# Two-layer transformer: pooling mixer, differential attention, gated feed-forward blocks

A Trainium2 kernel in Tile, and a series of changes to it. Each change is traced through the code, then its result is given.

The kernel carries 256 rows of width 2048 through a pooling mixer, a gated feed-forward, a differential attention layer and a second feed-forward. Weights stream through `wr` tiles in the order of `plan`, are split into high and low F32R parts in `wh` and `wl`, and `triple` issues three matmuls per product into six `mm` banks; `group_seven` forms a two-by-two block product from seven products. Activations live in 66 `hl` slots of 2 KiB per partition, while transposes and small products use two `ms` banks. Work of neighbouring phases waits as calls in the list `later`, and `run_later(pace)` issues some of them between weight pieces. Semaphores are generated from the order in which the code writes and reads tiles, so the place of a call in `later` decides what a reader finds and when a slot is released.

## The inputs

The reference program's inputs, by name, type and shape:

~~~text
x: float32 [1, 256, 2048]
norm_mix_pre: float32 [2, 2048]
norm_mix_post: float32 [2, 2048]
norm_ffn_pre: float32 [2, 2048]
norm_ffn_post: float32 [2, 2048]
w_pool: float32 [1, 4, 512, 512]
pool_scale: float32 [1, 2048]
kv_norm: float32 [2048]
w_kv: float32 [2048, 4096]
w_q: float32 [1, 2048, 2048]
lambda_q1: float32 [1, 128]
lambda_k1: float32 [1, 128]
lambda_q2: float32 [1, 128]
lambda_k2: float32 [1, 128]
subln_gain: float32 [1, 256]
w_o: float32 [1, 2048, 2048]
w_ffn_gate: float32 [2, 2048, 5632]
w_ffn_up: float32 [2, 2048, 5632]
w_ffn_down: float32 [2, 5632, 2048]
~~~

## The kernel

This version passes the check below. Parts that the changes do not touch are left out, as marked.

~~~python
import math
from contextlib import ExitStack
import numpy as np
import concourse.bass as bass
import concourse.tile as tile
from concourse import mybir
from concourse.masks import make_identity
from concourse._compat import with_exitstack
F32 = mybir.dt.float32
F32R = mybir.dt.float32r
I32 = mybir.dt.int32
AF = mybir.ActivationFunctionType
ALU = mybir.AluOpType
AX = mybir.AxisListType
PSUM = bass.MemoryType.PSUM
P = 128
D = 2048
S = 256
NT = D // P
DFF = 5632
FT = DFF // P
NH = 8
HD = 128
VD = 256
ROT = 32
CB = 512
KC = 2
AHEAD = 3
RAWS = 11
LEAD = 8
QT = 4
SETS = 4
SLOTS = 66
def seven(i):
    return True
HASTE = 200
WINDOWS = (2, 4, 8, 16)
EPS = 1e-6
SPAN = 144
LAMBDA_INIT = 0.8 - 0.6 * math.exp(-0.3 * 1)
SCALE = HD ** -0.5
MASKED = -1e30
LAM = 5 * NT + 2
NCOL = LAM + 4
RSQRT_SEED = float(0x5F3759DF)
@with_exitstack
def yoco_kernel(ctx: ExitStack, tc: tile.TileContext, ins, out):
    nc = tc.nc
    const = ctx.enter_context(tc.tile_pool(name="const", bufs=1))
    hlp = ctx.enter_context(tc.tile_pool(name="hlp", bufs=SLOTS))
    wp = ctx.enter_context(tc.tile_pool(name="wp", bufs=3))
    tmp = ctx.enter_context(tc.tile_pool(name="tmp", bufs=2))
    tiny = ctx.enter_context(tc.tile_pool(name="tiny", bufs=2))
    dram = ctx.enter_context(tc.tile_pool(name="dram", bufs=1, space=bass.MemoryType.DRAM))
    psm = ctx.enter_context(tc.tile_pool(name="psm", bufs=6, space=PSUM))
    pss = ctx.enter_context(tc.tile_pool(name="pss", bufs=2, space=PSUM))
    count = [0]
    def uid(s):
        count[0] += 1
        return f"{s}_{count[0]}"
    def slot(dtype=F32):
        return hlp.tile([P, 512], dtype, tag="hl", name=uid("hl"))
    def bank():
        return psm.tile([P, 512], F32, tag="mm", name=uid("mm"))
    def side():
        return pss.tile([P, 512], F32, tag="ms", name=uid("ms"))
    def half(tag="h", bufs=8):
        return tmp.tile([P, 256], F32, tag=tag, name=uid(tag), bufs=bufs)
    def small(n, tag, dtype=F32, bufs=2):
        return tiny.tile([P, n], dtype, tag=tag, name=uid(tag), bufs=bufs)
    xrow = [[slot() for _ in range(4)] for _ in range(2)]
    x_in = ins["x"][0]
    for c in range(4):
        for tb in range(2):
            (nc.sync, nc.scalar)[tb].dma_start(xrow[tb][c], x_in[tb * P:(tb + 1) * P, c * CB:(c + 1) * CB])
    band = []
    for i in range(2):
        band.append(slot()[:, :2 * (SPAN + 16)].rearrange("p (g u) -> p g u", g=2))
        nc.sync.dma_start(band[i], ins["band"][:, 2 * i:2 * i + 2, :])
    cols = const.tile([P, NCOL], F32, name="cols")
    nc.gpsimd.dma_start(cols, ins["cols"])
    ident = const.tile([P, P], F32, name="ident")
    make_identity(nc, ident)
    ones = const.tile([P, P], F32, name="ones")
    nc.gpsimd.memset(ones, 1.0)
    eps = const.tile([P, 1], F32, name="eps")
    nc.vector.memset(eps, EPS)
    mask = const.tile([P, 2 * P], F32, name="mask")
# ... lines 89 to 95 left out
    def piece(w, r, c0):
        pieces.append(w[r:r + KC * P, c0:c0 + CB].rearrange("(kt p) n -> p kt n", p=P))
        return len(pieces) - 1
    def plan_block(w, rows, c0):
        for r in range(0, rows, KC * P):
            plan.append(("split", piece(w, r, c0)))
    def plan_plain(w0, c0, w1, c1):
        for r in range(0, D, KC * P):
            for w, c in ((w0, c0), (w1, c1)):
                plan.append(("split", piece(w, r, c)))
    def plan_seven(w, c0, c1):
        half_rows = QT * P
        n = QT // KC
        key = len(pieces)
        def at(r0, c):
            return [piece(w, r0 + i * KC * P, c) for i in range(n)]
        order = {}
        b11, b12 = [], []
        for i in range(n):
            b11.append(piece(w, i * KC * P, c0))
            b12.append(piece(w, i * KC * P, c1))
        b22 = at(half_rows, c1)
        b21 = at(half_rows, c0)
        t1 = [("t1", key, i) for i in range(n)]
        early = [("sum", t1[i], b11[i], b12[i], True, False) for i in range(n)]
        early += [("sum", b12[i], b12[i], b22[i], False, False) for i in range(n)]
        place = len(plan)
        for i, e in enumerate(early):
            plan.insert(place - (len(early) - i) - 1, e) if place > 2 * len(early) else plan.append(e)
        t2 = [("sum", b11[i], t1[i], b22[i], False, False) for i in range(n)]
        t4 = [("sum", b21[i], b11[i], b21[i], False, True) for i in range(n)]
        body = []
        body += [("split", b11[i]) for i in range(n)]
        for i in range(n):
            body += [t2[i], ("split", b21[i])]
        body += [("split", b11[i]) for i in range(n)]
        for i in range(n):
            body += [t4[i], ("split", t1[i])]
        body += [("split", b12[i]) for i in range(n)]
        body += [("split", b22[i]) for i in range(n)]
        body += [("split", b21[i]) for i in range(n)]
        plan.extend(body)
        for r in range(2 * half_rows, D, KC * P):
            for c in (c0, c1):
                plan.append(("split", piece(w, r, c)))
    for g in range(4):
        plan_block(ins["w_pool"][0, g], CB, 0)
    LEFT = (FT - 4 * SETS) // KC
    ORDER = []
# ... lines 145 to 174 left out
    PAIRS = (DFF // CB - 1) // 2
    def plan_ffn(l):
        w_g, w_u = ins["w_ffn_gate"][l], ins["w_ffn_up"][l]
        plan_plain(w_g, 2 * PAIRS * CB, w_u, 2 * PAIRS * CB)
        for i in range(PAIRS):
            for n, w in enumerate((w_g, w_u)):
                if seven(2 * i + n):
                    plan_seven(w, 2 * i * CB, (2 * i + 1) * CB)
                else:
                    plan_plain(w, 2 * i * CB, w, (2 * i + 1) * CB)
        plan_down(ins["w_ffn_down"][l])
    plan_ffn(0)
    for c in (0, 2 * CB):
        plan_plain(ins["w_kv"], c, ins["w_kv"], c + CB)
    for c in (0, 2 * CB):
        plan_seven(ins["w_q"][0], c, c + CB)
    for b in range(4):
        plan_block(ins["w_kv"], D, D + b * CB)
    for b in range(4):
        plan_block(ins["w_o"][0], D, b * CB)
    plan_ffn(1)
    turns_of = {}
    for op in plan:
        for i in (op[1:2] if op[0] == "split" else op[2:4]):
            if isinstance(i, int):
                turns_of.setdefault(i, len(turns_of))
    by_turn = sorted(turns_of, key=turns_of.get)
    uses = {}
    for op in plan:
        for i in (op[1:2] if op[0] == "split" else op[1:4]):
            uses[i] = uses.get(i, 0) + 1
    ready = []
    loaded = [0]
    staged = [0]
    raws = {}
    def load_weights(upto):
        while loaded[0] < min(upto, len(by_turn)):
            i = by_turn[loaded[0]]
            raw = wp.tile([P, KC, CB], F32, tag="wr", name=uid("wr"), bufs=RAWS)
# ... lines 214 to 217 left out
    def behind(i, ins):
        if gate[i] is not None:
            tc.add_manual_dep(
                ins.ins, gate[i].ins.name,
                mybir.DependencyInfo(mybir.DependencyClass.NoSync, mybir.DependencyReason.DATA), reason="queue")
# ... lines 223 to 228 left out
    def stage_weights(upto):
        while len(ready) < upto and staged[0] < len(plan):
            op = plan[staged[0]]
            staged[0] += 1
            for i in (op[1:2] if op[0] == "split" else op[2:4]):
                if isinstance(i, int):
                    load_weights(turns_of[i] + 1)
            if op[0] == "sum":
                _, to, a, b, new, by_dma = op
                if new:
                    raws[to] = wp.tile([P, KC, CB], F32, tag="wr", name=uid("wr"), bufs=RAWS)
                dst, x0, x1 = taken(to), taken(a), taken(b)
                if by_dma:
                    nc.gpsimd.dma_start(dst, x0 if b == to else x1, accum_op=ALU.add)
                else:
                    behind(1, nc.vector.tensor_tensor(out=dst, in0=x0, in1=x1, op=ALU.add))
            else:
                src = taken(op[1])
                wh = wp.tile([P, KC, CB], F32R, tag="wh", name=uid("wh"), bufs=AHEAD + 1)
                wl = wp.tile([P, KC, CB], F32R, tag="wl", name=uid("wl"), bufs=AHEAD + 1)
                behind(0, nc.scalar.copy(wh, src))
                behind(1, nc.vector.tensor_tensor(out=wl, in0=src, in1=wh.bitcast(F32), op=ALU.subtract))
                ready.append((wh, wl))
            load_weights(loaded_for(staged[0]))
# ... lines 253 to 263 left out
    def take_weights():
        i = used[0]
        used[0] += 1
        got = ready[i]
        ready[i] = None
        return got
    def next_weights():
        stage_weights(used[0] + 1 + AHEAD)
        return take_weights()
    later = []
    def nothing():
        pass
    def run_later(n=1):
        for _ in range(min(n, len(later))):
            later.pop(0)()
# ... lines 279 to 283 left out
    def triple(ps, x, w, j, first, last):
        nc.tensor.matmul(ps, x[0], w[0][:, j, :], start=first, stop=False, skip_group_check=True)
        nc.tensor.matmul(ps, x[0], w[1][:, j, :], start=False, stop=False, skip_group_check=True)
        nc.tensor.matmul(ps, x[1], w[0][:, j, :], start=False, stop=last, skip_group_check=True)
    def group_plain(xs, feed=None, pace=lambda k0: 1, ahead=None):
        ps = [[bank() for _ in range(2)] for _ in range(2)]
        def product(tb, c, k0, w):
            for j in range(KC):
                k = k0 + j
                triple(ps[tb][c], parts(xs, k, tb), w, j, k == 0, k == NT - 1)
# ... lines 294 to 318 left out
        return [[lambda tb=tb, c=c: ps[tb][c] for c in range(2)] for tb in range(2)]
    def group_seven(xs, mix, pace=1):
        x, y = bank(), bank()
        z = v = None
        def product(ps, side_of, first, n=QT):
            for k0 in range(0, n, KC):
                w = next_weights()
                for j in range(KC):
                    triple(ps, side_of(k0 + j), w, j, first and k0 + j == 0, False)
                run_later(pace)
        def keep(ps):
            s = slot()
            with tc.high_priority(offset=HASTE):
                nc.scalar.copy(s, ps)
            return s
        def of(name):
            hi, lo = mix[name]
            return lambda k: (hi[:, k * P:(k + 1) * P], lo[:, k * P:(k + 1) * P])
        product(x, lambda k: parts(xs, k, 0), True)
        u1 = keep(x)
        product(y, lambda k: parts(xs, QT + k, 0), True)
        product(x, of("s2"), False)
        u2 = keep(x)
        z = bank()
        product(z, of("s1"), True)
        d = slot()
        with tc.high_priority(offset=HASTE):
            nc.vector.tensor_tensor(out=d, in0=z, in1=u2, op=ALU.subtract)
        product(x, of("s3"), False)
        u3 = keep(x)
        v = bank()
        product(v, of("s4"), True)
        product(x, lambda k: parts(xs, QT + k, 1), False)
        ps = [[y, v], [x, z]]
        for k0 in range(2 * QT, NT, KC):
            for c in range(2):
                w = next_weights()
                for tb in range(2):
                    for j in range(KC):
                        k = k0 + j
                        triple(ps[tb][c], parts(xs, k, tb), w, j, False, k == NT - 1)
                run_later(pace)
        def sum_of(ps, other, op):
            def get():
                s = slot()
                with tc.high_priority(offset=HASTE):
                    nc.vector.tensor_tensor(out=s, in0=ps, in1=other, op=op)
                return s
            return get
        return [
            [sum_of(y, u1, ALU.add), sum_of(v, d, ALU.add)],
            [lambda: x, sum_of(z, u3, ALU.subtract)],
        ]
    def block_r(xs, done, feed=None, tail=0, ps=None, k_from=0, pace=1, hold=None):
        fresh = ps is None
        if fresh:
            ps = [bank() for _ in range(2)]
        end = len(xs) - 1
        def product(tb, k0, w):
            for j in range(KC):
                k = k0 + j
                triple(ps[tb], parts(xs, k, tb), w, j, fresh and k == 0, k == end)
        tail *= KC
        for k0 in range(k_from, len(xs) - tail, KC):
            if feed is not None:
                feed(k0)
            w = next_weights()
            for tb in range(2):
                product(tb, k0, w)
            run_later(pace)
        if tail:
            k1 = len(xs) - tail
            ws = []
            stage_weights(used[0] + AHEAD + 1)
            for k0 in range(k1, len(xs), KC):
                if feed is not None:
                    feed(k0)
                ws.append(take_weights())
                product(0, k0, ws[-1])
            done(0, ps[0])
            rest = [lambda i=i, w=w: product(1, k1 + i * KC, w) for i, w in enumerate(ws)]
            rest.append(lambda: done(1, ps[1]))
            for i in range(len(ws) if hold is None else len(ws) - 1):
                rest.pop(0)()
                if i + 1 < len(ws):
                    stage_weights(used[0] + i + 1)
            if hold is None:
                rest.pop()()
            else:
                hold.extend(rest)
        else:
            for tb in range(2):
                done(tb, ps[tb])
    def split(dst, src, gain):
        hi, lo = dst[:, :S], dst[:, S:]
        if gain is None:
            i0 = nc.scalar.copy(hi, src)
            i1 = nc.vector.tensor_tensor(out=lo, in0=src, in1=hi.bitcast(F32), op=ALU.subtract)
        else:
            i0 = nc.scalar.mul(hi, src, gain)
            i1 = nc.vector.scalar_tensor_tensor(
                out=lo, in0=src, scalar=gain, in1=hi.bitcast(F32), op0=ALU.mult, op1=ALU.subtract)
        return i0, i1
    def rsqrt(src, scale, base=None, first=False):
        n = src.shape[1]
        a = small(n, "rs_a")
# ... lines 425 to 441 left out
    def gain_at(c0):
        return lambda k: cols[:, c0 + k:c0 + k + 1]
    mix_pre = [gain_at(0), gain_at(NT)]
    ffn_pre = [gain_at(2 * NT), gain_at(3 * NT)]
    kv_gain = gain_at(4 * NT)
    lam_p = small(2, "lam_p")
    for i in range(2):
        nc.vector.tensor_tensor(
            out=lam_p[:, i:i + 1], in0=cols[:, LAM + 2 * i:LAM + 2 * i + 1],
            in1=cols[:, LAM + 2 * i + 1:LAM + 2 * i + 2], op=ALU.mult)
    ps = side()
    nc.tensor.matmul(ps[:, 0:2], ones, lam_p, start=True, stop=True)
    lam_e = small(2, "lam_e")
    nc.scalar.activation(lam_e, ps[:, 0:2], AF.Exp)
    neg_lam = const.tile([P, 1], F32, name="neg_lam")
    nc.vector.tensor_tensor(out=neg_lam, in0=lam_e[:, 1:2], in1=lam_e[:, 0:1], op=ALU.subtract)
    nc.vector.tensor_scalar(out=neg_lam, in0=neg_lam, scalar1=-LAMBDA_INIT, scalar2=None, op0=ALU.add)
    idle = side()
    for _ in range(18):
        nc.tensor.matmul(idle[:, :P], ones, ident, start=True, stop=True)
    nc.scalar.activation(small(2, "warm"), lam_e, AF.Sqrt)
    subln = const.tile([P, 2], F32, name="subln")
    nc.vector.tensor_scalar(out=subln, in0=cols[:, 5 * NT:5 * NT + 2], scalar1=1.0 - LAMBDA_INIT, scalar2=None, op0=ALU.mult)
    def on_rows(v):
        rows = [None] * 4
        def load(c):
            if rows[c] is None:
                rows[c] = slot()
            nc.sync.dma_start(rows[c], v[c * CB:(c + 1) * CB].partition_broadcast(P))
        return rows, [lambda c=c: load(c) for c in range(4)]
    def mean_rsqrt(ss, first=False):
        ms = small(1, "ms")
        nc.vector.tensor_reduce(out=ms, in_=ss, axis=AX.X, op=ALU.add)
        return rsqrt(ms, 1.0 / D, None, first)
    def square(src, total):
        nc.scalar.activation(slot(), src, AF.Square, accum_out=total)
    def sums():
        return [small(4, "ss", bufs=4) for _ in range(2)]
# ... lines 480 to 508 left out
    def windows(k):
        g = k // 4
        ps = side()
        sl = slice((k % 4) * P, (k % 4 + 1) * P)
        nc.tensor.matmul(
            ps[:, :SPAN], xrow[0][g][:, sl], bs0[g], start=True, stop=False, skip_group_check=True)
        nc.tensor.matmul(
            ps[:, P:S], xrow[1][g][:, sl], bs1[g], start=False, stop=True, skip_group_check=True)
        ins = split(xs[k], ps[:, :S], mix_pre[0](k))
        if k == 1:
            gate[:] = ins
    def add(m, r, tb, c, sl=slice(0, CB)):
        return nc.vector.scalar_tensor_tensor(
            out=xrow[tb][c][:, sl], in0=m[tb][c][:, sl], scalar=r[tb],
            in1=xrow[tb][c][:, sl], op0=ALU.mult, op1=ALU.add)
    def residual(m, r, rest, gain, hold, keep=None, full=None):
        xs = [slot(F32R) for _ in range(NT)]
        done = [0]
        def ahead(tb):
            if tb:
                for sl in (slice(0, 256), slice(256, 512)):
                    add(m, r, 1, 0, sl)
            ps = side()
            at = slice(tb * P, (tb + 1) * P)
            for k in range(4):
                nc.tensor.transpose(
                    out=ps[:, k * P:(k + 1) * P], in_=xrow[tb][0][:, k * P:(k + 1) * P], identity=ident)
            def split_at(k):
                hi, lo = xs[k][:, at], xs[k][:, S + tb * P:S + (tb + 1) * P]
                src = ps[:, k * P:(k + 1) * P]
                i0 = nc.scalar.mul(hi, src, gain(k))
                i1 = nc.vector.scalar_tensor_tensor(
                    out=lo, in0=src, scalar=gain(k), in1=hi.bitcast(F32), op0=ALU.mult, op1=ALU.subtract)
                if k == 1:
                    gate[:] = [i0, i1]
            if tb == 0:
                hold.pop(0)()
            for k in range(2):
                split_at(k)
            between.append(lambda: [split_at(k) for k in range(2, 4)])
            if tb == 0:
                hold.pop()()
            else:
                between.pop()()
            if keep is not None:
                for i in range(2):
                    nc.vector.tensor_copy(
                        keep[i].rearrange("p (j t) -> p j t", j=2)[:, :, at],
                        ps[:, i * S:(i + 1) * S].rearrange("p (j t) -> p j t", j=2))
            for i in range(2 if full is not None else 0):
                if not tb:
                    full.append(slot())
                for j in range(2):
                    nc.scalar.mul(
                        full[i][:, j * S + tb * P:j * S + (tb + 1) * P],
                        ps[:, (2 * i + j) * P:(2 * i + j + 1) * P], gain(2 * i + j))
            if tb:
                behind(1, add(m, r, 0, 1))
                add(m, r, 1, 1)
                done[0] = 2
        def turn(i):
            ps = side()
            for j in range(2):
                k = 2 * i + j
                for tb in range(2):
                    nc.tensor.transpose(
                        out=ps[:, j * S + tb * P:j * S + (tb + 1) * P],
                        in_=xrow[tb][k // 4][:, (k % 4) * P:(k % 4 + 1) * P], identity=ident)
            for j in range(2):
                ins = split(xs[2 * i + j], ps[:, j * S:(j + 1) * S], gain(2 * i + j))
            if i == 0:
                gate[:] = ins
            if keep is not None:
                nc.vector.tensor_copy(keep[i], ps)
            if full is not None and i < QT:
                full.append(slot())
                for j in range(2):
                    nc.scalar.mul(full[i][:, j * S:(j + 1) * S], ps[:, j * S:(j + 1) * S], gain(2 * i + j))
        def feed(k0):
            while done[0] < min(NT // 2, k0 // 2 + 2):
                i = done[0]
                if i == 0:
                    add(m, r, 1, 0, slice(0, 128))
                    add(m, r, 1, 0, slice(128, 256))
                elif i == 1:
                    add(m, r, 1, 0, slice(256, 512))
                if i in (1, 3, 5):
                    c = (i + 1) // 2
                    behind(1, add(m, r, 0, c))
                    add(m, r, 1, c)
                turn(i)
                if i in (1, 2, 3) and rest:
                    behind(1, rest.pop(0)())
                done[0] += 1
        ss2 = sums()
        r_col = []
        def squares(c):
            for tb in range(2):
                square(xrow[tb][c], ss2[tb][:, c:c + 1])
        later[:0] = [nothing, nothing] + [f for c in range(4) for f in (lambda c=c: squares(c), nothing)] + [
            lambda: r_col.extend(mean_rsqrt(ss2[tb]) for tb in range(2)),
        ]
        return xs, feed, r_col, ahead
    between = []
    def project(blocks, gain_rows, scale_rows=None, feed=None, tail=2, ready=None, sets=None, pool=False, hold=None):
        m = [[None] * 4 for _ in range(2)]
        ss = sums()
        r = [None, None]
        base = [None, None]
        rest = []
        def finish(c, tb, ps):
            m[tb][c] = slot()
            src = ps
            if scale_rows is not None:
                src = m[tb][c]
                nc.vector.tensor_tensor(out=src, in0=ps, in1=scale_rows[c], op=ALU.mult)
            square(src, ss[tb][:, c:c + 1])
            if c == 3 and tb and between:
                between.pop()()
            if c == 2:
                base[tb] = small(1, "base")
                nc.vector.tensor_reduce(out=base[tb], in_=ss[tb][:, :3], axis=AX.X, op=ALU.add)
                nc.vector.tensor_scalar(
                    out=base[tb], in0=base[tb], scalar1=1.0 / D, scalar2=EPS, op0=ALU.mult, op1=ALU.add)
                nc.scalar.activation(small(1, "warm"), base[tb], AF.Sqrt)
            if c == 3:
                r[tb] = rsqrt(ss[tb][:, 3:], 1.0 / D, base[tb], True)
                rest.append(lambda: nc.vector.tensor_tensor(out=m[tb][c], in0=src, in1=gain_rows[c], op=ALU.mult))
                if ready is not None:
                    ready(tb, m, r, rest)
                elif tb == 0:
                    add(m, r, 0, 0)
            else:
                nc.vector.tensor_tensor(out=m[tb][c], in0=src, in1=gain_rows[c], op=ALU.mult)
        if pool:
            for c in range(2):
                block_r(blocks[c], lambda tb, ps: finish(c, tb, ps), lambda k0: feed(c, k0))
            ps = [[bank() for _ in range(2)] for _ in range(2)]
            stage_weights(used[0] + AHEAD + 1)
            ws = []
            def product(tb, c, k0, w):
                xs = blocks[c]
                for j in range(KC):
                    k = k0 + j
                    triple(ps[tb][c - 2], parts(xs, k, tb), w, j, k == 0, k == len(xs) - 1)
            for tb in range(2):
                for c in (2, 3):
                    for k0 in range(0, len(blocks[c]), KC):
                        if tb == 0:
                            feed(c, k0)
                            ws.append(take_weights())
                            product(tb, c, k0, ws[-1])
                        elif len(ws) == 1:
                            hold.append(lambda c=c, k0=k0, w=ws[0]: product(1, c, k0, w))
                        else:
                            product(tb, c, k0, ws.pop(0))
                            stage_weights(used[0] + 4 - len(ws))
                    if hold:
                        hold.append(lambda c=c: finish(c, 1, ps[1][c - 2]))
                    else:
                        finish(c, tb, ps[tb][c - 2])
            return m, r, rest
        if sets is None:
            for c in range(4):
                block_r(blocks[c], lambda tb, ps: finish(c, tb, ps), feed and (lambda k0: feed(c, k0)),
                        tail if c == 3 else 0, hold=hold)
            return m, r, rest
        hs, side_of, loads, midway = sets
        for c in (0, 2):
            loads[c]()
            banks = {}
            def at(name):
                fresh = name not in banks
                if fresh:
                    banks[name] = side() if name == "c" else bank()
                return banks[name], fresh
            home = {"b11": "a", "b21": "y", "t2": "b", "t1": "e", "t3": "c", "b22": "v", "t4": "w"}
            left = iter(range(4 * SETS, FT, KC))
            for step in ORDER:
                if step is None:
                    k0 = next(left)
                    feed(c, k0)
                    w = next_weights()
                    for tb in range(2):
# ... lines 693 to 703 left out
            def total(a, b, op):
                s = slot()
                with tc.high_priority(offset=HASTE):
                    nc.vector.tensor_tensor(out=s, in0=a, in1=b, op=op)
                return s
# ... lines 709 to 714 left out
            u2 = None
            loads[c + 1]()
            finish(c, 0, total(banks["y"], u1, ALU.add))
            finish(c, 1, total(banks["w"], u3, ALU.add))
            u1 = None
            ps = [banks["v"], banks["e"]]
            banks.clear()
            if c:
                midway()
            def done(tb, ps):
                finish(c + 1, tb, total(ps, (d, u3)[tb], (ALU.add, ALU.subtract)[tb]))
            block_r(hs, done, lambda k0: feed(c + 1, k0), tail if c else 0, ps, 4 * SETS, hold=hold)
        return m, r, rest
    fed = [0]
    def feed_windows(g, k0):
        if k0 == 0 and g < 3:
            loads[g + 1]()
            more[g + 1]()
        while fed[0] < min(NT, 4 * g + k0 + 4):
            windows(fed[0])
            fed[0] += 1
    hold = []
    m, r, rest = project([xs[4 * g:4 * g + 4] for g in range(4)], post_rows, scale_rows, feed_windows, pool=True, hold=hold)
    def mixes(full):
        n = QT // 2
        made = {}
        def total(name, a, b, op):
            out = made[name] = slot()
            o3 = out.rearrange("p (k t) -> p k t", k=QT)
            for i in range(n):
                nc.vector.tensor_tensor(out=o3[:, 2 * i:2 * i + 2, :], in0=a(i), in1=b(i), op=op)
        def block(half, tb):
            return lambda i: full[half * n + i].rearrange("p (k t) -> p k t", k=2)[:, :, tb * P:(tb + 1) * P]
        def sum_at(name):
            return lambda i: made[name].rearrange("p (k t) -> p k t", k=QT)[:, 2 * i:2 * i + 2, :]
        mix = {}
        def cut(name):
            hi, lo = slot(F32R), slot(F32R)
            nc.scalar.copy(hi, made[name])
            nc.vector.tensor_tensor(out=lo, in0=made[name], in1=hi.bitcast(F32), op=ALU.subtract)
            mix[name] = (hi, lo)
        steps = [
            lambda: total("s1", block(0, 1), block(1, 1), ALU.subtract),
            lambda: total("s2", sum_at("s1"), block(0, 0), ALU.subtract),
            lambda: cut("s2"),
            lambda: total("s4", sum_at("s2"), block(1, 0), ALU.add),
            lambda: cut("s1"),
            lambda: total("s3", block(0, 0), block(0, 1), ALU.subtract),
            lambda: cut("s4"),
            lambda: cut("s3"),
        ]
        return mix, steps
    def put_away():
        rest_at = dram.tile([S, D], F32, tag="rest", name=uid("rest"), bufs=2)
        for tb in range(2):
            for c in range(4):
                nc.gpsimd.dma_start(rest_at[tb * P:(tb + 1) * P, c * CB:(c + 1) * CB], xrow[tb][c])
                xrow[tb][c] = None
        def back():
            for c in range(4):
                for tb in range(2):
                    xrow[tb][c] = slot()
                    nc.gpsimd.dma_start(xrow[tb][c], rest_at[tb * P:(tb + 1) * P, c * CB:(c + 1) * CB])
        return back
    def hidden(xs, feed, r_col, full, ahead):
        ht = [None] * FT
        last = 2 * PAIRS
        back = []
        def turn_block(b, h):
            for i in range(2):
                def turn(i=i):
                    ps = side()
                    for j in range(2):
                        k = 2 * i + j
                        for tb in range(2):
                            nc.tensor.transpose(
                                out=ps[:, j * S + tb * P:j * S + (tb + 1) * P],
                                in_=h[tb][:, k * P:(k + 1) * P], identity=ident)
                    t = ht[4 * b + 2 * i] = slot()
                    nc.scalar.copy(t, ps)
                later.append(turn)
        def gated(src, tb):
            g = slot()
            nc.scalar.activation(g, src, AF.Silu, scale=r_col[tb])
            return g
# ... lines 800 to 808 left out
        def cut(hi, lo, src):
            nc.scalar.copy(hi, src)
            nc.vector.tensor_tensor(out=lo, in0=src, in1=hi.bitcast(F32), op=ALU.subtract)
# ... lines 812 to 838 left out
        def set_sums(i):
# ... lines 840 to 844 left out
            def half_of(t, n):
                return t[:, n * S:(n + 1) * S].rearrange("p (k t) -> p k t", k=2)
# ... lines 847 to 858 left out
            def half_pair(hi, lo, a, b):
                return lambda j: (hi[:, a + j * P:a + (j + 1) * P], lo[:, b + j * P:b + (j + 1) * P])
            made["t2"] = half_pair(hi23, lo23, 0, 0)
            made["t3"] = half_pair(hi23, lo23, S, S)
            made["b22"] = half_pair(both, both, 0, S)
        def side_of(c, i, name):
            if not c:
                if name == "b11":
# ... lines 867 to 874 left out
            return got
        def feed_hidden(c, k0):
            if not c:
                for k in range(k0, min(FT, k0 + 2 * KC), 2):
                    split_hidden(k)
        def ahead_of_down():
            set_blocks(0)
            split_hidden(4 * SETS)
# ... lines 883 to 889 left out
        for i in range(PAIRS):
            g = None
            for n in range(2):
                if i == PAIRS - 1 and n == 1:
                    later.extend([nothing] * 16 + [ahead_of_down])
                if seven(2 * i + n):
                    while len(mix) < 4:
                        run_later()
                    out = group_seven(xs, mix)
                else:
                    out = group_plain(xs)
# ... lines 901 to 905 left out
                else:
                    for c in range(2):
                        h = [times(out[tb][c](), g[tb][c], tb) for tb in range(2)]
                        turn_block(2 * i + c, h)
        while not back:
            run_later()
        return hs, side_of, feed_hidden, back[0]
    full = []
    xs, feed, r_col, ahead = residual(m, r, rest, ffn_pre[0], hold, full=full)
    hs, side_of, feed_hidden, back = hidden(xs, feed, r_col, full, ahead)
    xs = full = None
    post_rows, loads = on_rows(ins["norm_ffn_post"][0])
    hold = []
    m, r, rest = project(
        None, post_rows, feed=feed_hidden, tail=4, sets=(hs, side_of, loads, back), hold=hold)
    xt = [slot() for _ in range(NT // 2)]
    xs, feed, r_col, ahead = residual(m, r, rest, kv_gain, hold, xt)
    xq = [slot(F32R) for _ in range(NT)]
    full_q = []
    def part_of(k):
        return xt[k // 2][:, (k % 2) * S:(k % 2 + 1) * S]
    def fill(i):
        full_q.append(slot())
        for j in range(2):
            nc.scalar.mul(full_q[i][:, j * S:(j + 1) * S], part_of(2 * i + j), mix_pre[1](2 * i + j))
    rope = slot()[:, :4 * ROT].rearrange("p (b a d) -> p b a d", b=2, a=2)
    nc.scalar.dma_start(rope, ins["rope"].rearrange("(b p) a d -> p b a d", p=P))
    def rotated(src, tb):
        row = slot()
        nc.scalar.mul(row, src, r_col[tb])
        top = row.rearrange("p (h d) -> p h d", h=CB // HD)[:, :, :ROT]
        sw = half()[:, :CB // HD * ROT].rearrange("p (h d) -> p h d", h=CB // HD)
        n = ROT // 2
        for to, at in ((slice(0, n), slice(n, ROT)), (slice(n, ROT), slice(0, n))):
            nc.vector.tensor_tensor(
                out=sw[:, :, to], in0=top[:, :, at],
                in1=rope[:, tb, 1, to].unsqueeze(1).to_broadcast([P, CB // HD, n]), op=ALU.mult)
        nc.vector.tensor_tensor(
            out=top, in0=top, in1=rope[:, tb, 0, :].unsqueeze(1).to_broadcast([P, CB // HD, ROT]), op=ALU.mult)
        nc.vector.tensor_tensor(out=top, in0=top, in1=sw, op=ALU.add)
        return row
    def head_of(row, i):
        ps = side()
        for j in range(2):
            for tb in range(2):
                nc.tensor.transpose(
                    out=ps[:, j * S + tb * P:j * S + (tb + 1) * P],
                    in_=row[tb][:, (2 * i + j) * P:(2 * i + j + 1) * P], identity=ident)
        pair = slot()
        nc.scalar.copy(pair, ps)
        return pair
    keys = [None] * NH
    back = []
    def key(h, row, i):
        keys[h] = head_of(row, i)
    mix_q, steps = mixes(full_q)
# ... lines 962 to 979 left out
    attn = [None] * NH
    def softmax(h, q):
        k = keys[h]
        at = []
        for qb in range(2):
            nk = (qb + 1) * P
            sc_ps = side()
            for j in range(2):
                nc.tensor.matmul(
                    sc_ps[:, j * nk:(j + 1) * nk], q[:, j * S + qb * P:j * S + (qb + 1) * P],
                    k[:, j * S:j * S + nk], start=True, stop=True)
            sc = slot()
            sc3 = sc[:, :2 * nk].rearrange("p (j k) -> p j k", j=2)
            nc.vector.scalar_tensor_tensor(
                out=sc3, in0=sc_ps[:, :2 * nk].rearrange("p (j k) -> p j k", j=2), scalar=SCALE,
                in1=mask[:, 2 * P - nk:].unsqueeze(1).to_broadcast([P, 2, nk]), op0=ALU.mult, op1=ALU.add)
            top = small(2, "sm_max")
            nc.vector.tensor_reduce(out=top, in_=sc3, axis=AX.X, op=ALU.max, negate=True)
            tot = small(2, "sm_sum")
            for j in range(2):
                nc.scalar.activation(
                    sc3[:, j, :], sc3[:, j, :], AF.Exp, bias=top[:, j:j + 1], accum_out=tot[:, j:j + 1])
            rec = small(2, "sm_rec")
            nc.vector.reciprocal(rec, tot)
            nc.vector.tensor_tensor(out=rec[:, 1:2], in0=rec[:, 1:2], in1=neg_lam, op=ALU.mult)
            a = half()
            nc.vector.tensor_scalar(
                out=a[:, :nk], in0=sc3[:, 0, :], scalar1=rec[:, 0:1], scalar2=None, op0=ALU.mult)
            nc.vector.scalar_tensor_tensor(
                out=a[:, :nk], in0=sc3[:, 1, :], scalar=rec[:, 1:2], in1=a[:, :nk], op0=ALU.mult, op1=ALU.add)
            at.append(a)
        attn[h] = at
    a_t = [None] * NH
    def turn(h):
        at = attn[h]
        ps = side()
        for i, (qb, kb) in enumerate(((0, 0), (1, 0), (1, 1))):
            nc.tensor.transpose(
                out=ps[:, i * P:(i + 1) * P], in_=at[qb][:, kb * P:(kb + 1) * P], identity=ident)
        a_t[h] = slot()
        nc.scalar.copy(a_t[h][:, :3 * P], ps[:, :3 * P])
    for c in range(2):
        while len(mix_q) < 4 or None in keys[:4 * c]:
            run_later()
        got = group_seven(xq, mix_q)
        to_q, to_a, to_t = [], [], []
        for b in range(2):
            row = [rotated(got[tb][b](), tb) for tb in range(2)]
            for i in range(2):
                q = []
                h = 4 * c + 2 * b + i
                to_q.append(lambda q=q, row=row, i=i: q.append(head_of(row, i)))
                to_a.append(lambda q=q, h=h: softmax(h, q.pop()))
                to_t.append(lambda h=h: turn(h))
        later.extend([
            to_q[0], to_q[1], nothing, to_a[0], to_q[2], nothing, to_a[1], to_q[3], nothing, to_a[2],
            to_t[0], nothing, to_a[3], to_t[1], nothing, to_t[2], nothing, nothing, to_t[3],
        ])
    xo = [slot(F32R) for _ in range(NT)]
    o_row = [None] * NH
    def values(h, v):
        hc = slice((h % 2) * VD, (h % 2 + 1) * VD)
        a = a_t[h]
        ps = side()
        nc.tensor.matmul(ps[:, :VD], a[:, 0:P], v[0][:, hc], start=True, stop=True)
        nc.tensor.matmul(ps[:, VD:], a[:, P:2 * P], v[0][:, hc], start=True, stop=False)
        nc.tensor.matmul(ps[:, VD:], a[:, 2 * P:3 * P], v[1][:, hc], start=False, stop=True)
        so = small(2, "o_ss")
        for qb in range(2):
            j = half()
            nc.scalar.activation(j, ps[:, qb * VD:(qb + 1) * VD], AF.Square, accum_out=so[:, qb:qb + 1])
        r = rsqrt(so, 1.0 / VD)
        o = o_row[h] = slot()
        for qb in range(2):
            nc.scalar.mul(o[:, qb * VD:(qb + 1) * VD], ps[:, qb * VD:(qb + 1) * VD], r[:, qb:qb + 1])
    def outputs(h):
        o = o_row[h]
        ps = side()
        for vb in range(2):
            for qb in range(2):
                nc.tensor.transpose(
                    out=ps[:, vb * S + qb * P:vb * S + (qb + 1) * P],
                    in_=o[:, qb * VD + vb * P:qb * VD + (vb + 1) * P], identity=ident)
        for vb in range(2):
            split(xo[2 * h + vb], ps[:, vb * S:(vb + 1) * S], subln[:, vb:vb + 1])
    post_rows, loads = on_rows(ins["norm_mix_post"][1])
    later.extend(loads)
    for b in range(4):
        v = [slot() for _ in range(2)]
        block_r(xs, lambda tb, ps: nc.scalar.mul(v[tb], ps, r_col[tb]), pace=2 if b else 1)
        hs = [2 * b, 2 * b + 1]
        vals = [lambda h=h, v=v: values(h, v) for h in hs]
        outs = [lambda h=h: outputs(h) for h in hs]
        steps = [vals[0], nothing, vals[1], outs[0], nothing, outs[1]]
        if b < 2:
            later[:0] = steps
        else:
            later.extend(steps)
    back[0]()
    hold = []
    m, r, rest = project([xo] * 4, post_rows, tail=4, hold=hold)
    full = []
    xs, feed, r_col, ahead = residual(m, r, rest, ffn_pre[1], hold, full=full)
    hs, side_of, feed_hidden, back = hidden(xs, feed, r_col, full, ahead)
    xs = full = None
    def store(tb, m, r, rest):
        for c in range(4):
            if c == 3:
                rest.pop()()
            add(m, r, tb, c)
            nc.sync.dma_start(out[0, tb * P:(tb + 1) * P, c * CB:(c + 1) * CB], xrow[tb][c])
    post_rows, loads = on_rows(ins["norm_ffn_post"][1])
    project(None, post_rows, feed=feed_hidden, tail=AHEAD + 1, ready=store, sets=(hs, side_of, loads, back))
_ROWS = ["norm_mix_post", "norm_ffn_post", "pool_scale"]
_COLS = [
    "norm_mix_pre", "norm_ffn_pre", "kv_norm", "subln_gain", "lambda_q1", "lambda_k1", "lambda_q2", "lambda_k2",
]
_WEIGHTS = ["w_pool", "w_kv", "w_q", "w_o", "w_ffn_gate", "w_ffn_up", "w_ffn_down"]
# ... lines 1098 to 1119 left out
def kernel(**inputs):
# ... lines 1121 to 1126 left out
    for name, a in {**given, **_tables()}.items():
        a = np.ascontiguousarray(a)
        arrays[f"in_{name}"] = a
        aps[name] = nc.dram_tensor(f"in_{name}", a.shape, mybir.dt.from_np(a.dtype), kind="ExternalInput").ap()
    out = nc.dram_tensor("out_0", (1, S, D), F32, kind="ExternalOutput").ap()
# ... lines 1132 to 1136 left out
~~~

## The check

Each version is built for the chip and then run in the instruction-level simulator with its race detector on. The run must end, and the outputs must be finite and agree with the reference within bounds. A version can fail by a data race (a PSUM bank conflict among them), a semaphore race, a deadlock, NaN or inf, wrong values, a read of memory that it has not written, or a refusal by the build. The simulator fills memory that was never written with NaN and refuses most reads of bytes that still belong to an earlier tile. Tile gives a tile its slot at its first write; tiles of one tag take their slots in the order in which the code first writes them, while other ready work may be reordered; a deadlock over slots is found when the kernel is built.

## Change 1, to the kernel above

~~~diff
--- before.py
+++ after.py
@@ -190,8 +190,9 @@
         plan_seven(ins["w_q"][0], c, c + CB)
     for b in range(4):
         plan_block(ins["w_kv"], D, D + b * CB)
-    for b in range(4):
-        plan_block(ins["w_o"][0], D, b * CB)
+    plan_block(ins["w_o"][0], D, 0)
+    plan_seven(ins["w_o"][0], CB, 2 * CB)
+    plan_block(ins["w_o"][0], D, 3 * CB)
     plan_ffn(1)
     turns_of = {}
     for op in plan:
@@ -610,7 +611,7 @@
         ]
         return xs, feed, r_col, ahead
     between = []
-    def project(blocks, gain_rows, scale_rows=None, feed=None, tail=2, ready=None, sets=None, pool=False, hold=None):
+    def project(blocks, gain_rows, scale_rows=None, feed=None, tail=2, ready=None, sets=None, pool=False, hold=None, mix=None):
         m = [[None] * 4 for _ in range(2)]
         ss = sums()
         r = [None, None]
@@ -669,9 +670,14 @@
                         finish(c, tb, ps[tb][c - 2])
             return m, r, rest
         if sets is None:
-            for c in range(4):
-                block_r(blocks[c], lambda tb, ps: finish(c, tb, ps), feed and (lambda k0: feed(c, k0)),
-                        tail if c == 3 else 0, hold=hold)
+            block_r(blocks[0], lambda tb, ps: finish(0, tb, ps))
+            while len(mix) < 4:
+                run_later()
+            got = group_seven(blocks[0], mix)
+            for c in (1, 2):
+                for tb in range(2):
+                    finish(c, tb, got[tb][c - 1]())
+            block_r(blocks[3], lambda tb, ps: finish(3, tb, ps), None, tail, hold=hold)
             return m, r, rest
         hs, side_of, loads, midway = sets
         for c in (0, 2):
@@ -1036,6 +1042,8 @@
             to_t[0], nothing, to_a[3], to_t[1], nothing, to_t[2], nothing, nothing, to_t[3],
         ])
     xo = [slot(F32R) for _ in range(NT)]
+    full_o = []
+    mix_o, mix_steps = mixes(full_o)
     o_row = [None] * NH
     def values(h, v):
         hc = slice((h % 2) * VD, (h % 2 + 1) * VD)
@@ -1062,6 +1070,10 @@
                     in_=o[:, qb * VD + vb * P:qb * VD + (vb + 1) * P], identity=ident)
         for vb in range(2):
             split(xo[2 * h + vb], ps[:, vb * S:(vb + 1) * S], subln[:, vb:vb + 1])
+        if h < QT:
+            full_o.append(slot())
+            for vb in range(2):
+                nc.scalar.mul(full_o[h][:, vb * S:(vb + 1) * S], ps[:, vb * S:(vb + 1) * S], subln[:, vb:vb + 1])
     post_rows, loads = on_rows(ins["norm_mix_post"][1])
     later.extend(loads)
     for b in range(4):
@@ -1072,12 +1084,12 @@
         outs = [lambda h=h: outputs(h) for h in hs]
         steps = [vals[0], nothing, vals[1], outs[0], nothing, outs[1]]
         if b < 2:
-            later[:0] = steps
+            later[:0] = steps + mix_steps * (b == 1)
         else:
             later.extend(steps)
     back[0]()
     hold = []
-    m, r, rest = project([xo] * 4, post_rows, tail=4, hold=hold)
+    m, r, rest = project([xo] * 4, post_rows, tail=4, hold=hold, mix=mix_o)
     full = []
     xs, feed, r_col, ahead = residual(m, r, rest, ffn_pre[1], hold, full=full)
     hs, side_of, feed_hidden, back = hidden(xs, feed, r_col, full, ahead)
~~~

The change computes the two middle column blocks of `w_o` with `group_seven`, fed by `mix_o`, which is built from new `full_o` tiles filled in `outputs`. Two things are to be checked: whether the `hl` slots suffice for `full_o` and `mix_o` beside all other live tiles, and whether `mix_steps` in `later` leave every `xo` tile and `post_rows` entry written before its first read.

`mix_steps` run in value block 2. Live there are `xs` 16, `xo` 8 for heads 0 to 3, `full_o` 4, the four sums and eight `mix_o` parts 12, `a_t` at most 6, two `v` pairs 4, `o_row` 2 and one gain row: 53. Adding all 8 `xrow` tiles gives 61 of 66. In `project`, `xo` 16, `mix_o` 8, `xrow` 8, `post_rows` 4, `m` 8, seven `group_seven` slots and one `square` scratch make 52. The slots suffice.

The second attention group's 14 + 8 = 22 `run_later` calls cover the first list's 19 steps, so the value blocks begin with 19 steps and 4 loads. They make 8, 16, 16 and 16 calls. Block 1 goes from 21 to 5; 14 steps go in front, and block 2 leaves 3 loads. Block 3 runs these and heads 4 and 5.

Only heads 6 and 7 remain. In the first `block_r` of `project`, `outs[1]` follows the piece at `k0` 10, so `xo[12]` to `xo[15]` are written before `k0` 12. Every gain row is loaded before any `finish`.

Verdict: it passes the check.

Result: the version passed the check.

## Change 2, to the kernel above

~~~diff
--- before.py
+++ after.py
@@ -30,7 +30,7 @@
 LEAD = 8
 QT = 4
 SETS = 4
-SLOTS = 66
+SLOTS = 68
 def seven(i):
     return True
 HASTE = 200
@@ -64,7 +64,7 @@
         return psm.tile([P, 512], F32, tag="mm", name=uid("mm"))
     def side():
         return pss.tile([P, 512], F32, tag="ms", name=uid("ms"))
-    def half(tag="h", bufs=8):
+    def half(tag="h", bufs=4):
         return tmp.tile([P, 256], F32, tag=tag, name=uid(tag), bufs=bufs)
     def small(n, tag, dtype=F32, bufs=2):
         return tiny.tile([P, n], dtype, tag=tag, name=uid(tag), bufs=bufs)
@@ -72,7 +72,7 @@
     x_in = ins["x"][0]
     for c in range(4):
         for tb in range(2):
-            (nc.sync, nc.scalar)[tb].dma_start(xrow[tb][c], x_in[tb * P:(tb + 1) * P, c * CB:(c + 1) * CB])
+            nc.sync.dma_start(xrow[tb][c], x_in[tb * P:(tb + 1) * P, c * CB:(c + 1) * CB])
     band = []
     for i in range(2):
         band.append(slot()[:, :2 * (SPAN + 16)].rearrange("p (g u) -> p g u", g=2))
@@ -396,16 +396,14 @@
                 ws.append(take_weights())
                 product(0, k0, ws[-1])
             done(0, ps[0])
-            rest = [lambda i=i, w=w: product(1, k1 + i * KC, w) for i, w in enumerate(ws)]
-            rest.append(lambda: done(1, ps[1]))
-            for i in range(len(ws) if hold is None else len(ws) - 1):
-                rest.pop(0)()
+            for i, w in enumerate(ws):
+                product(1, k1 + i * KC, w)
                 if i + 1 < len(ws):
                     stage_weights(used[0] + i + 1)
             if hold is None:
-                rest.pop()()
+                done(1, ps[1])
             else:
-                hold.extend(rest)
+                hold.append(lambda: done(1, ps[1]))
         else:
             for tb in range(2):
                 done(tb, ps[tb])
@@ -533,7 +531,7 @@
             for k in range(4):
                 nc.tensor.transpose(
                     out=ps[:, k * P:(k + 1) * P], in_=xrow[tb][0][:, k * P:(k + 1) * P], identity=ident)
-            def split_at(k):
+            for k in range(4):
                 hi, lo = xs[k][:, at], xs[k][:, S + tb * P:S + (tb + 1) * P]
                 src = ps[:, k * P:(k + 1) * P]
                 i0 = nc.scalar.mul(hi, src, gain(k))
@@ -541,15 +539,6 @@
                     out=lo, in0=src, scalar=gain(k), in1=hi.bitcast(F32), op0=ALU.mult, op1=ALU.subtract)
                 if k == 1:
                     gate[:] = [i0, i1]
-            if tb == 0:
-                hold.pop(0)()
-            for k in range(2):
-                split_at(k)
-            between.append(lambda: [split_at(k) for k in range(2, 4)])
-            if tb == 0:
-                hold.pop()()
-            else:
-                between.pop()()
             if keep is not None:
                 for i in range(2):
                     nc.vector.tensor_copy(
@@ -566,6 +555,9 @@
                 behind(1, add(m, r, 0, 1))
                 add(m, r, 1, 1)
                 done[0] = 2
+            else:
+                for f in hold:
+                    f()
         def turn(i):
             ps = side()
             for j in range(2):
@@ -609,7 +601,6 @@
             lambda: r_col.extend(mean_rsqrt(ss2[tb]) for tb in range(2)),
         ]
         return xs, feed, r_col, ahead
-    between = []
     def project(blocks, gain_rows, scale_rows=None, feed=None, tail=2, ready=None, sets=None, pool=False, hold=None):
         m = [[None] * 4 for _ in range(2)]
         ss = sums()
@@ -623,8 +614,6 @@
                 src = m[tb][c]
                 nc.vector.tensor_tensor(out=src, in0=ps, in1=scale_rows[c], op=ALU.mult)
             square(src, ss[tb][:, c:c + 1])
-            if c == 3 and tb and between:
-                between.pop()()
             if c == 2:
                 base[tb] = small(1, "base")
                 nc.vector.tensor_reduce(out=base[tb], in_=ss[tb][:, :3], axis=AX.X, op=ALU.add)
@@ -658,15 +647,14 @@
                             feed(c, k0)
                             ws.append(take_weights())
                             product(tb, c, k0, ws[-1])
-                        elif len(ws) == 1:
-                            hold.append(lambda c=c, k0=k0, w=ws[0]: product(1, c, k0, w))
                         else:
                             product(tb, c, k0, ws.pop(0))
-                            stage_weights(used[0] + 4 - len(ws))
-                    if hold:
+                            if ws:
+                                stage_weights(used[0] + 4 - len(ws))
+                    if tb == 0:
+                        finish(c, tb, ps[tb][c - 2])
+                    else:
                         hold.append(lambda c=c: finish(c, 1, ps[1][c - 2]))
-                    else:
-                        finish(c, tb, ps[tb][c - 2])
             return m, r, rest
         if sets is None:
             for c in range(4):
@@ -1031,10 +1019,8 @@
                 to_q.append(lambda q=q, row=row, i=i: q.append(head_of(row, i)))
                 to_a.append(lambda q=q, h=h: softmax(h, q.pop()))
                 to_t.append(lambda h=h: turn(h))
-        later.extend([
-            to_q[0], to_q[1], nothing, to_a[0], to_q[2], nothing, to_a[1], to_q[3], nothing, to_a[2],
-            to_t[0], nothing, to_a[3], to_t[1], nothing, to_t[2], nothing, nothing, to_t[3],
-        ])
+        for i in range(4):
+            later.extend([to_q[i], nothing, to_a[i], nothing, to_t[i]])
     xo = [slot(F32R) for _ in range(NT)]
     o_row = [None] * NH
     def values(h, v):
~~~

The change reduces `half` to four buffers, raises `SLOTS`, loads `x` on one queue, reorders the attention steps, and leaves only the second row half's finishing calls in `hold`. Two things are to be checked: whether every call in `hold` runs before `r[1]` and `m[1]` are read, and whether four `h` buffers cover the tiles that `softmax` keeps until `turn`.

`block_r` appends one call, `hold.append(lambda: done(1, ps[1]))`; the pool branch appends the `finish` calls of columns 2 and 3 in that order, so `base[1]` exists when `r[1]` is formed. `ahead` with `tb` 0 reads `xrow[0][0]`, already updated by `add(m, r, 0, 0)`, and ends with `for f in hold:`. It is the earlier of the two calls: in the kernel above, `hold.pop()()` with `tb` 0 forms the `r[1]` that the `tb` 1 call reads. Outside `finish`, `r[1]` and `m[1]` are first read in that `tb` 1 call, in `add(m, r, 1, 0, sl)`, and `feed` then starts from `done[0] = 2`. Every held call precedes its readers.

Each `softmax` makes two `a = half()` tiles, last read by `turn(h)`. The list is `to_q[i], nothing, to_a[i], nothing, to_t[i]`, so one head's pair is released before the next head's is made. A `j` in `values` can fall in between, but each has its last access before another is made. Code order needs 2 + 1 = 3 of 4 buffers. Four 1 KiB buffers pay for two 2 KiB slots.

Verdict: it passes the check.

Result: the version passed the check.

## Change 3, on top of change 2

~~~diff
--- before.py
+++ after.py
@@ -72,7 +72,7 @@
     x_in = ins["x"][0]
     for c in range(4):
         for tb in range(2):
-            nc.sync.dma_start(xrow[tb][c], x_in[tb * P:(tb + 1) * P, c * CB:(c + 1) * CB])
+            (nc.sync, nc.scalar)[tb].dma_start(xrow[tb][c], x_in[tb * P:(tb + 1) * P, c * CB:(c + 1) * CB])
     band = []
     for i in range(2):
         band.append(slot()[:, :2 * (SPAN + 16)].rearrange("p (g u) -> p g u", g=2))
@@ -400,10 +400,7 @@
                 product(1, k1 + i * KC, w)
                 if i + 1 < len(ws):
                     stage_weights(used[0] + i + 1)
-            if hold is None:
-                done(1, ps[1])
-            else:
-                hold.append(lambda: done(1, ps[1]))
+            done(1, ps[1])
         else:
             for tb in range(2):
                 done(tb, ps[tb])
@@ -454,9 +451,6 @@
     neg_lam = const.tile([P, 1], F32, name="neg_lam")
     nc.vector.tensor_tensor(out=neg_lam, in0=lam_e[:, 1:2], in1=lam_e[:, 0:1], op=ALU.subtract)
     nc.vector.tensor_scalar(out=neg_lam, in0=neg_lam, scalar1=-LAMBDA_INIT, scalar2=None, op0=ALU.add)
-    idle = side()
-    for _ in range(18):
-        nc.tensor.matmul(idle[:, :P], ones, ident, start=True, stop=True)
     nc.scalar.activation(small(2, "warm"), lam_e, AF.Sqrt)
     subln = const.tile([P, 2], F32, name="subln")
     nc.vector.tensor_scalar(out=subln, in0=cols[:, 5 * NT:5 * NT + 2], scalar1=1.0 - LAMBDA_INIT, scalar2=None, op0=ALU.mult)
@@ -519,7 +513,7 @@
         return nc.vector.scalar_tensor_tensor(
             out=xrow[tb][c][:, sl], in0=m[tb][c][:, sl], scalar=r[tb],
             in1=xrow[tb][c][:, sl], op0=ALU.mult, op1=ALU.add)
-    def residual(m, r, rest, gain, hold, keep=None, full=None):
+    def residual(m, r, rest, gain, keep=None, full=None):
         xs = [slot(F32R) for _ in range(NT)]
         done = [0]
         def ahead(tb):
@@ -555,9 +549,6 @@
                 behind(1, add(m, r, 0, 1))
                 add(m, r, 1, 1)
                 done[0] = 2
-            else:
-                for f in hold:
-                    f()
         def turn(i):
             ps = side()
             for j in range(2):
@@ -601,7 +592,7 @@
             lambda: r_col.extend(mean_rsqrt(ss2[tb]) for tb in range(2)),
         ]
         return xs, feed, r_col, ahead
-    def project(blocks, gain_rows, scale_rows=None, feed=None, tail=2, ready=None, sets=None, pool=False, hold=None):
+    def project(blocks, gain_rows, scale_rows=None, feed=None, tail=2, ready=None, sets=None, pool=False):
         m = [[None] * 4 for _ in range(2)]
         ss = sums()
         r = [None, None]
@@ -651,15 +642,12 @@
                             product(tb, c, k0, ws.pop(0))
                             if ws:
                                 stage_weights(used[0] + 4 - len(ws))
-                    if tb == 0:
-                        finish(c, tb, ps[tb][c - 2])
-                    else:
-                        hold.append(lambda c=c: finish(c, 1, ps[1][c - 2]))
+                    finish(c, tb, ps[tb][c - 2])
             return m, r, rest
         if sets is None:
             for c in range(4):
                 block_r(blocks[c], lambda tb, ps: finish(c, tb, ps), feed and (lambda k0: feed(c, k0)),
-                        tail if c == 3 else 0, hold=hold)
+                        tail if c == 3 else 0)
             return m, r, rest
         hs, side_of, loads, midway = sets
         for c in (0, 2):
@@ -711,7 +699,7 @@
                 midway()
             def done(tb, ps):
                 finish(c + 1, tb, total(ps, (d, u3)[tb], (ALU.add, ALU.subtract)[tb]))
-            block_r(hs, done, lambda k0: feed(c + 1, k0), tail if c else 0, ps, 4 * SETS, hold=hold)
+            block_r(hs, done, lambda k0: feed(c + 1, k0), tail if c else 0, ps, 4 * SETS)
         return m, r, rest
     fed = [0]
     def feed_windows(g, k0):
@@ -721,8 +709,7 @@
         while fed[0] < min(NT, 4 * g + k0 + 4):
             windows(fed[0])
             fed[0] += 1
-    hold = []
-    m, r, rest = project([xs[4 * g:4 * g + 4] for g in range(4)], post_rows, scale_rows, feed_windows, pool=True, hold=hold)
+    m, r, rest = project([xs[4 * g:4 * g + 4] for g in range(4)], post_rows, scale_rows, feed_windows, pool=True)
     def mixes(full):
         n = QT // 2
         made = {}
@@ -899,15 +886,13 @@
             run_later()
         return hs, side_of, feed_hidden, back[0]
     full = []
-    xs, feed, r_col, ahead = residual(m, r, rest, ffn_pre[0], hold, full=full)
+    xs, feed, r_col, ahead = residual(m, r, rest, ffn_pre[0], full=full)
     hs, side_of, feed_hidden, back = hidden(xs, feed, r_col, full, ahead)
     xs = full = None
     post_rows, loads = on_rows(ins["norm_ffn_post"][0])
-    hold = []
-    m, r, rest = project(
-        None, post_rows, feed=feed_hidden, tail=4, sets=(hs, side_of, loads, back), hold=hold)
+    m, r, rest = project(None, post_rows, feed=feed_hidden, sets=(hs, side_of, loads, back))
     xt = [slot() for _ in range(NT // 2)]
-    xs, feed, r_col, ahead = residual(m, r, rest, kv_gain, hold, xt)
+    xs, feed, r_col, ahead = residual(m, r, rest, kv_gain, xt)
     xq = [slot(F32R) for _ in range(NT)]
     full_q = []
     def part_of(k):
@@ -1010,17 +995,16 @@
         while len(mix_q) < 4 or None in keys[:4 * c]:
             run_later()
         got = group_seven(xq, mix_q)
-        to_q, to_a, to_t = [], [], []
         for b in range(2):
             row = [rotated(got[tb][b](), tb) for tb in range(2)]
             for i in range(2):
                 q = []
                 h = 4 * c + 2 * b + i
-                to_q.append(lambda q=q, row=row, i=i: q.append(head_of(row, i)))
-                to_a.append(lambda q=q, h=h: softmax(h, q.pop()))
-                to_t.append(lambda h=h: turn(h))
-        for i in range(4):
-            later.extend([to_q[i], nothing, to_a[i], nothing, to_t[i]])
+                later.extend([
+                    lambda q=q, row=row, i=i: q.append(head_of(row, i)), nothing,
+                    lambda q=q, h=h: softmax(h, q.pop()), nothing,
+                    lambda h=h: turn(h),
+                ])
     xo = [slot(F32R) for _ in range(NT)]
     o_row = [None] * NH
     def values(h, v):
@@ -1062,10 +1046,9 @@
         else:
             later.extend(steps)
     back[0]()
-    hold = []
-    m, r, rest = project([xo] * 4, post_rows, tail=4, hold=hold)
+    m, r, rest = project([xo] * 4, post_rows, tail=4)
     full = []
-    xs, feed, r_col, ahead = residual(m, r, rest, ffn_pre[1], hold, full=full)
+    xs, feed, r_col, ahead = residual(m, r, rest, ffn_pre[1], full=full)
     hs, side_of, feed_hidden, back = hidden(xs, feed, r_col, full, ahead)
     xs = full = None
     def store(tb, m, r, rest):
~~~

The change removes `hold` from `project` and `residual`, finishes the second row half at once, drops the `idle` matmuls, shortens one tail, and loads `x` on two queues. Two things are to be checked: whether finishing inside `project` keeps slot and bank first writes in an order that can be satisfied, and whether every remaining call matches the new signatures, with `xt` arriving as `keep`.

In the pool branch `finish(c, tb, ps[tb][c - 2])` stands behind the products of its bank, and in `block_r` `done(1, ps[1])` stands behind the last `product(1, k1 + i * KC, w)`. Each reads a bank whose matmuls come earlier in the code, and `finish` writes `m[tb][c]` (outside the pool branch `m[tb][3]` is written by a call in `rest`), with `base[tb]` at `c` 2 and `r[tb]` at `c` 3, so no first write waits for a later one. The pool's four banks of six are last read before the next group asks for any. A tail of two pieces keeps two of the four `wh` and `wl` buffers; a tail of four keeps all, and the first product of the second half releases one before `stage_weights(used[0] + i + 1)` asks for it. Nothing reads `idle`.

The parameters are now `m, r, rest, gain, keep=None, full=None`. `residual(m, r, rest, kv_gain, xt)` places `xt` fifth, as `keep`; the other two calls name `full=full`. No `project` call passes `hold`. `block_r(hs, done, lambda k0: feed(c + 1, k0), tail if c else 0, ps, 4 * SETS)` fills `feed`, `tail`, `ps` and `k_from` in order. `ahead` finds `r[1]` set when `project` returns.

Verdict: it passes the check.

Result: the version passed the check.

## Change 4, on top of change 1

~~~diff
--- before.py
+++ after.py
@@ -30,7 +30,7 @@
 LEAD = 8
 QT = 4
 SETS = 4
-SLOTS = 66
+SLOTS = 68
 def seven(i):
     return True
 HASTE = 200
@@ -64,7 +64,7 @@
         return psm.tile([P, 512], F32, tag="mm", name=uid("mm"))
     def side():
         return pss.tile([P, 512], F32, tag="ms", name=uid("ms"))
-    def half(tag="h", bufs=8):
+    def half(tag="h", bufs=4):
         return tmp.tile([P, 256], F32, tag=tag, name=uid(tag), bufs=bufs)
     def small(n, tag, dtype=F32, bufs=2):
         return tiny.tile([P, n], dtype, tag=tag, name=uid(tag), bufs=bufs)
~~~

The change halves the `half` buffers from eight to four and raises `SLOTS` from 66 to 68. Two things are to be checked: whether the third head's `softmax` can get its `a` tiles under tag `h` when its step precedes the first head's `turn` in `later`, and whether the two added `hl` slots fit in the SBUF space available.

Each `softmax` makes two `a = half()` tiles, last read by `turn`. Heads 0 and 1 hold all four when head 2 asks, but `turn(0)` needs no `h` tile, and its `ps` comes next behind head 2's two `sc_ps`, which free themselves. It may run early as ready work, so head 2 proceeds. The bytes balance: four 1 KiB buffers against two 2 KiB slots.

The 22 `run_later` calls of the second group cover the first list's 19 steps, so value block 0 runs eight steps of the second list, through `to_a[1]` and `to_q[3]`. Heads 4 and 5 hold 4 of 4 `h` buffers, their turns still queued. `later[:0] = steps` then puts `values(0)`, `values(1)` and `outputs(0)` in front.

`values(0)` needs `j = half()` for its Square activation and must wait for `turn(4)`. The `ps` of `turn(4)` comes behind that of `outputs(0)` in the `ms` order. `outputs(0)` reads `o_row[0]`, which needs `r`, computed from `so`, which that Square writes. Both `ms` slots stay with `values(0)` and `values(1)`. The circle is closed.

Verdict: it deadlocks.

Result: the version deadlocked.

~~~text
DeadlockException: Deadlock detected!
Tile h_2099_8694 (needed by I-8695, InstActivation from kernel.py::1058) is waiting for a slot of tag 'h' of pool 'tmp' (bufs=4); all of that tag's slots are held by h_2055_8528, h_2061_8544, h_2078_8621, h_2084_8637.
Tile wh_2332_9531 (needed by I-9533, InstTensorCopy from kernel.py::250) is waiting for a slot of tag 'wh' of pool 'wp' (bufs=4); all of that tag's slots are held by wh_2289_9395, wh_2292_9413, wh_2295_9431, wh_2318_9489.
Tile wr_2314_9479 (needed by I-9480, InstDMACopy from kernel.py::215) is waiting for a slot of tag 'wr' of pool 'wp' (bufs=11); all of that tag's slots are held by wr_2249_9237, wr_2254_9259, wr_2269_9303, wr_2283_9345, wr_2287_9372, wr_2291_9399, wr_2297_9435, wr_2310_9471, wr_2311_9473, wr_2312_9475, wr_2313_9477.
[cut]
~~~

## Change 5, on top of change 3

~~~diff
--- before.py
+++ after.py
@@ -72,7 +72,7 @@
     x_in = ins["x"][0]
     for c in range(4):
         for tb in range(2):
-            (nc.sync, nc.scalar)[tb].dma_start(xrow[tb][c], x_in[tb * P:(tb + 1) * P, c * CB:(c + 1) * CB])
+            nc.sync.dma_start(xrow[tb][c], x_in[tb * P:(tb + 1) * P, c * CB:(c + 1) * CB])
     band = []
     for i in range(2):
         band.append(slot()[:, :2 * (SPAN + 16)].rearrange("p (g u) -> p g u", g=2))
@@ -396,11 +396,16 @@
                 ws.append(take_weights())
                 product(0, k0, ws[-1])
             done(0, ps[0])
-            for i, w in enumerate(ws):
-                product(1, k1 + i * KC, w)
+            rest = [lambda i=i, w=w: product(1, k1 + i * KC, w) for i, w in enumerate(ws)]
+            rest.append(lambda: done(1, ps[1]))
+            for i in range(len(ws) if hold is None else len(ws) - 1):
+                rest.pop(0)()
                 if i + 1 < len(ws):
                     stage_weights(used[0] + i + 1)
-            done(1, ps[1])
+            if hold is None:
+                rest.pop()()
+            else:
+                hold.extend(rest)
         else:
             for tb in range(2):
                 done(tb, ps[tb])
@@ -451,6 +456,9 @@
     neg_lam = const.tile([P, 1], F32, name="neg_lam")
     nc.vector.tensor_tensor(out=neg_lam, in0=lam_e[:, 1:2], in1=lam_e[:, 0:1], op=ALU.subtract)
     nc.vector.tensor_scalar(out=neg_lam, in0=neg_lam, scalar1=-LAMBDA_INIT, scalar2=None, op0=ALU.add)
+    idle = side()
+    for _ in range(18):
+        nc.tensor.matmul(idle[:, :P], ones, ident, start=True, stop=True)
     nc.scalar.activation(small(2, "warm"), lam_e, AF.Sqrt)
     subln = const.tile([P, 2], F32, name="subln")
     nc.vector.tensor_scalar(out=subln, in0=cols[:, 5 * NT:5 * NT + 2], scalar1=1.0 - LAMBDA_INIT, scalar2=None, op0=ALU.mult)
~~~

The change issues all `x` loads from `nc.sync`, restores the `rest` list and `hold` branch in `block_r`, and restores the `idle` matmuls. Two things are to be checked: whether `block_r` runs every second-half product and then `done(1, ps[1])` for callers that pass no `hold`, and whether `idle`, which nothing reads, gives its `ms` slot back to later `side()` tiles.

The tail branch is reached with `tail` 2, 4 and `AHEAD + 1`, and none of these callers passes `hold`. `ws` therefore has 2 or 4 pieces and `rest` 3 or 5 calls. With `hold is None` the loop runs `len(ws)` times; `rest.pop(0)()` issues the products in order, each lambda carrying its own `i=i, w=w`, with `stage_weights(used[0] + i + 1)` between them. One call is left, and `rest.pop()()` runs it: `done(1, ps[1])`, behind the product that carries `stop=last`. No second-half product is lost, and the `hold.extend(rest)` arm is not entered.

`idle` takes one of the two `ms` slots. Its 18 matmuls read `ones` and `ident`, both written earlier, and each has `start=True`, so each overwrites the same 128 columns. A tile's release depends on its accessors alone; after the last of these matmuls the slot is free, with or without a reader. The other slot, held by the lambda product's `ps`, is released by the `AF.Exp` activation. The later `side()` tiles find both slots. Each `xrow` tile keeps the wait on its own load.

Verdict: it passes the check.

Result: the version passed the check.

## Change 6, on top of change 1

~~~diff
--- before.py
+++ after.py
@@ -1078,7 +1078,7 @@
     later.extend(loads)
     for b in range(4):
         v = [slot() for _ in range(2)]
-        block_r(xs, lambda tb, ps: nc.scalar.mul(v[tb], ps, r_col[tb]), pace=2 if b else 1)
+        block_r(xs, lambda tb, ps: nc.scalar.mul(v[tb], ps, r_col[tb]), pace=1)
         hs = [2 * b, 2 * b + 1]
         vals = [lambda h=h, v=v: values(h, v) for h in hs]
         outs = [lambda h=h: outputs(h) for h in hs]
~~~

The change sets the `pace` of the four value blocks to one, so each weight piece runs a single `later` step. Two things are to be checked: whether `outputs` has written each `xo` tile before the first `block_r` of `project` reads it, and whether the `loads` queued in `later` have filled `post_rows` before `finish` uses them.

`outputs(h)` writes `xo[2 * h]` and `xo[2 * h + 1]`. The second group's 22 `run_later` calls cover the first list's 19 steps, so the value blocks begin with 19 steps and 4 loads. Each block now makes 8 calls. Block 0 leaves 15, and 6 go in front. Block 1 leaves 13, and 14 go in front. Block 2 runs heads 2 and 3 and two `mix_steps`, leaving 19; heads 4 and 5 add 6 behind. Block 3 leaves 17, and 6 more go behind.

In `project` the first `block_r` reads `xo[0]` to `xo[7]` at `k0` 0 to 6, all written. After those pieces it has run only `to_a[3]`, `to_t[1]`, `nothing` and `to_t[2]`. The piece at `k0` 8 reads `xo[8]`, but `outputs(4)` was fifteenth in the queue. `xo[8]` has had no first write and so no slot; the matmul reads bytes of an earlier tile.

`post_rows` is not where it breaks: the block's eighth call is the first load, so `post_rows[0]` is filled when `finish(0, tb, ps)` follows.

Verdict: it reads memory that it has not written, or goes out of bounds.

Result: the version read memory that it had not written, or went out of bounds.

~~~text
RuntimeError: Attempt to read data for sbuf tensor hl_2022_8417 (id: 1870) accessed memory that's potentially conflicting with
  - hl_1564_6540 (line 62, id: 1461)
~~~

## Change 7, on top of change 2

~~~diff
--- before.py
+++ after.py
@@ -72,7 +72,7 @@
     x_in = ins["x"][0]
     for c in range(4):
         for tb in range(2):
-            nc.sync.dma_start(xrow[tb][c], x_in[tb * P:(tb + 1) * P, c * CB:(c + 1) * CB])
+            (nc.sync, nc.scalar)[tb].dma_start(xrow[tb][c], x_in[tb * P:(tb + 1) * P, c * CB:(c + 1) * CB])
     band = []
     for i in range(2):
         band.append(slot()[:, :2 * (SPAN + 16)].rearrange("p (g u) -> p g u", g=2))
@@ -1019,8 +1019,10 @@
                 to_q.append(lambda q=q, row=row, i=i: q.append(head_of(row, i)))
                 to_a.append(lambda q=q, h=h: softmax(h, q.pop()))
                 to_t.append(lambda h=h: turn(h))
-        for i in range(4):
-            later.extend([to_q[i], nothing, to_a[i], nothing, to_t[i]])
+        later.extend([
+            to_q[0], to_q[1], nothing, to_a[0], to_q[2], nothing, to_a[1], to_q[3], nothing, to_a[2],
+            to_t[0], nothing, to_a[3], to_t[1], nothing, to_t[2], nothing, nothing, to_t[3],
+        ])
     xo = [slot(F32R) for _ in range(NT)]
     o_row = [None] * NH
     def values(h, v):
@@ -1063,7 +1065,7 @@
             later.extend(steps)
     back[0]()
     hold = []
-    m, r, rest = project([xo] * 4, post_rows, tail=4, hold=hold)
+    m, r, rest = project([xo] * 4, post_rows, tail=4)
     full = []
     xs, feed, r_col, ahead = residual(m, r, rest, ffn_pre[1], hold, full=full)
     hs, side_of, feed_hidden, back = hidden(xs, feed, r_col, full, ahead)
~~~

The change loads `x` on two queues, restores the interleaved order of the attention steps, and no longer passes `hold` to the `w_o` `project`. Two things are to be checked: whether four `h` buffers let the third head's `softmax` proceed when its step precedes the first `turn`, and whether `residual` is right with an empty `hold` after `block_r` finishes both row halves itself.

`softmax` makes two `a = half()` tiles per head, last read by `turn`. When head 2 asks, heads 0 and 1 hold all four, but `turn(0)` takes no `h` tile and may run early as ready work, so head 2 proceeds. Without `hold`, `block_r` calls `done(1, ps[1])` itself; `r[1]` and `m[1]` are set, and `for f in hold:` over an empty list does nothing.

The break is in `values`. The second group's 22 `run_later` calls cover the first list's 19 steps, and value block 0 makes eight calls: three `to_q`, two `nothing`, `to_a[0]`, `to_a[1]`, and `to_q[3]` last. Heads 4 and 5 now hold 4 of 4 `h` buffers. `later[:0] = steps` puts `values(0)`, `values(1)` and `outputs(0)` before their turns.

The Square in `values(0)` needs `j = half()`, so it waits for `turn(4)`. In the `ms` order, the `ps` of `turn(4)` stands behind that of `outputs(0)`. `outputs(0)` reads `o_row[0]`, scaled by `r` from `so`, which that Square must write. `values(0)` and `values(1)` keep both `ms` slots. Each waits for the next.

Verdict: it deadlocks.

Result: the version deadlocked.

~~~text
DeadlockException: Deadlock detected!
Tile h_2099_8694 (needed by I-8695, InstActivation from kernel.py::1038) is waiting for a slot of tag 'h' of pool 'tmp' (bufs=4); all of that tag's slots are held by h_2055_8528, h_2061_8544, h_2078_8621, h_2084_8637.
Tile wh_2308_9473 (needed by I-9475, InstTensorCopy from kernel.py::249) is waiting for a slot of tag 'wh' of pool 'wp' (bufs=4); all of that tag's slots are held by wh_2273_9355, wh_2276_9373, wh_2279_9391, wh_2294_9431.
Tile wr_2331_9564 (needed by I-9565, InstDMACopy from kernel.py::214) is waiting for a slot of tag 'wr' of pool 'wp' (bufs=11); all of that tag's slots are held by wr_2250_9245, wr_2265_9296, wr_2269_9323, wr_2272_9341, wr_2275_9359, wr_2278_9377, wr_2281_9395, wr_2296_9435, wr_2310_9477, wr_2313_9495, wr_2327_9537.
[cut]
~~~
